# A change to a kernel

A Trainium2 kernel in raw Bass. Each change is traced through the code before it is run; then its result is given, and at the end why.

## The inputs

From the reference program:

~~~python
D_MODEL = 1024
BATCH = 1
SEQ = 1024
DEPTH = 1
DEC_BATCH = 8
DEC_SEQ = 4
PAST_LEN = 8192
PAGE_SIZE = 128
MIX_WIDTH = D_MODEL
POOL_WIDTH = MIX_WIDTH // 2
CONV_WIDTH = MIX_WIDTH - POOL_WIDTH
POOL_WINDOWS = (2, 4, 8, 16)
N_POOL_GROUPS = len(POOL_WINDOWS)
POOL_GROUP = POOL_WIDTH // N_POOL_GROUPS
POOL_STATE = max(POOL_WINDOWS) - 1
CONV_KERNEL = 31
CONV_STATE = CONV_KERNEL - 1
N_IN = POOL_WIDTH + 2 * CONV_WIDTH
PEER_HEADS = 8
PEER_KEY_DIM = 256
PEER_HALF = PEER_KEY_DIM // 2
N_KEYS = 128
N_EXPERTS = N_KEYS * N_KEYS
PEER_TOPK = 16
PEER_BLOCK = 128
N_MOD = 6
EPS = 1e-6
kernel_name = 'hybrid_pool_conformer_peer_adaln_step'
_drawn_inputs = setup_inputs
def setup_inputs(seed: int = 0) -> dict:
    key = jax.random.key(seed)
    ks = jax.random.split(key, 24)
    f32 = jnp.float32
    nrm = lambda k, shp, s: (jax.random.normal(k, shp, f32) * s).astype(f32)
    D = D_MODEL
    return {
        'x_prompt': nrm(ks[0], (BATCH, SEQ, D), 1.0),
        'x_sample': nrm(ks[1], (DEC_BATCH, DEC_SEQ, D), 1.0),
        'state_pool': nrm(ks[2], (DEPTH, DEC_BATCH, POOL_STATE, POOL_WIDTH), 1.0),
        'state_conv': nrm(ks[3], (DEPTH, DEC_BATCH, CONV_STATE, CONV_WIDTH), 0.5),
        'c_prompt': nrm(ks[4], (BATCH, D), 1.0),
        'c_sample': nrm(ks[5], (DEC_BATCH, D), 1.0),
        'w_ada': nrm(ks[6], (DEPTH, D, N_MOD * D), 0.5 * D ** -0.5),
        'b_ada': nrm(ks[7], (DEPTH, N_MOD * D), 0.02),
        'g_norm1': 1.0 + nrm(ks[8], (DEPTH, D), 0.05),
        'g_norm2': 1.0 + nrm(ks[9], (DEPTH, D), 0.05),
        'w_in': nrm(ks[10], (DEPTH, D, N_IN), D ** -0.5),
        'b_in': nrm(ks[11], (DEPTH, N_IN), 0.02),
        'w_pool': nrm(ks[12], (DEPTH, N_POOL_GROUPS, POOL_GROUP, POOL_GROUP), POOL_GROUP ** -0.5),
        'pool_scale': 1.0 + nrm(ks[13], (DEPTH, POOL_WIDTH), 0.1),
        'conv_w': nrm(ks[14], (DEPTH, CONV_KERNEL, 1, CONV_WIDTH), CONV_KERNEL ** -0.5),
        'conv_b': nrm(ks[15], (DEPTH, CONV_WIDTH), 0.02),
        'ln_g': 1.0 + nrm(ks[16], (DEPTH, CONV_WIDTH), 0.05),
        'ln_b': nrm(ks[17], (DEPTH, CONV_WIDTH), 0.02),
        'w_out': nrm(ks[18], (DEPTH, MIX_WIDTH, D), MIX_WIDTH ** -0.5),
        'b_out': nrm(ks[19], (DEPTH, D), 0.02),
        'w_query': nrm(ks[20], (DEPTH, D, PEER_HEADS * PEER_KEY_DIM), D ** -0.5),
        'sub_keys': nrm(ks[21], (DEPTH, PEER_HEADS, 2, N_KEYS, PEER_HALF), PEER_HALF ** -0.5),
        'u_table': nrm(ks[22], (DEPTH, N_EXPERTS, D), D ** -0.5),
        'v_table': nrm(ks[23], (DEPTH, N_EXPERTS, D), PEER_HEADS ** -0.5),
        'g_final': 1.0 + nrm(jax.random.fold_in(key, 99), (D,), 0.05),
    }
def setup_inputs(seed=0):
    import zlib
    import numpy as np
    out = dict(_drawn_inputs(seed))
    spreads = {}
    factors = {'g_norm2': 4.178,
     'b_in': 2.816,
     'pool_scale': 2.735,
     'conv_b': 8.0,
     'ln_g': 6.482,
     'ln_b': 21.447,
     'b_out': 6.887}
    for name, (base, spread) in spreads.items():
        noise = np.random.default_rng([zlib.crc32(name.encode()), seed]).standard_normal(out[name].shape)
        drawn = base * np.exp(spread * noise) if base else spread * noise
        out[name] = __import__('jax').numpy.asarray(drawn.astype(out[name].dtype))
    for name, factor in factors.items():
        out[name] = (out[name] * factor).astype(out[name].dtype)
    return out
~~~

## The kernel

This version passes the check below. Parts that the changes do not touch are left out, as marked.

~~~python
from contextlib import ExitStack
import concourse.bass as bass
from concourse import mybir
F32 = mybir.dt.float32
U32 = mybir.dt.uint32
ALU = mybir.AluOpType
ACT = mybir.ActivationFunctionType
AX = mybir.AxisListType.X
P = 128
D = 1024
KC = D // P
T = 1024
NB = T // P
NS = 8
TS = 4
S = NS * TS
NT = T + S
NR = 1 + NS
G = 4
WIN = [2, 4, 8, 16]
PS = 15
CK = 31
CS = CK - 1
GW = G * P
EPS = 1e-6
H = 8
K = 16
NKEY = 128
HALF = 512
CH = 4
NCH = P // CH
NSG = S // 4
PARTS = 4
PK = H * K // PARTS
PIECES = 6
NU = 6
NV = 6
# ... lines 38 to 47 stand in the diff
TILES = [("ada", n) for n in range(4)] + [("in", 0, m) for m in range(3)] + [("ada", n) for n in range(4, 10)]
TILES += [("out", 0, h) for h in range(2)] + [("q", 0, q) for q in range(PARTS)] + [("ada", 10), ("ada", 11)]
FIRST = len(TILES)
for g_ in range(1, NG):
    TILES += [("in", g_, m) for m in range(3)] + [("out", g_, h) for h in range(2)] + [("q", g_, q) for q in range(PARTS)]
TILE_NO = {t: i for i, t in enumerate(TILES)}
PLACE = [i % 3 if i < FIRST else (i - FIRST) % 2 for i in range(len(TILES))]
NTH = [sum(1 for j in range(i) if PLACE[j] == PLACE[i]) for i in range(len(TILES))]
BEFORE = [max([j for j in range(i) if PLACE[j] == PLACE[i]], default=None) for i in range(len(TILES))]
def rows(b):
    return P if b < NB else S
def query_no(part, b):
    g = GROUP_OF[b]
    return PARTS * sum(len(x) for x in GROUPS[:g]) + part * len(GROUPS[g]) + GROUPS[g].index(b)
def query_steps(todo):
    out = [("q", *todo[0]), ("s", *todo[0]), ("gap", 1)]
    for i, (part, b) in enumerate(todo):
        more = todo[i + 1:i + 2]
        out += [("top", part, b, 0)] + [("q", *x) for x in more] + [("top", part, b, 1), ("top", part, b, 2), ("top", part, b, 3)]
        out += [("s", *x) for x in more] + [("top", part, b, 4), ("top", part, b, 5)]
        if i and todo[i - 1][0] == PARTS - 1:
            out.append(("turn", todo[i - 1][1]))
    return out + [("gap", 1), ("turn", todo[-1][1])]
def mixer_steps(g):
    bs = GROUPS[g]
    out = [("state",), ("gap", 1)] if SB in bs else []
    for b in bs:
        out += [("xn", b), ("gap", 2), ("x", b)]
    out += [("gap", 2)] if SB in bs else []
    out += [("in", g, m, c) for m in range(3) for c in range(G)]
    out += [("conv", g, c, h) for c in range(G) for h in range(2)]
    out += [("pool", g, c) for c in range(G)]
    out += [("mean", g), ("gap", 2), ("var", g), ("gap", 1), ("silu", g), ("gap", 1)]
    for i, b in enumerate(bs):
        if b == SB:
            out += [("gap", 1), ("turn2", bs[i - 1]), ("out", b), ("gap", 3), ("norm", b)]
        else:
            out += [("out", b)] + ([("turn2", bs[i - 1])] if i else []) + [("gap", 1), ("norm", b), ("gap", 1)]
    return out + [("gap", 2), ("turn2", bs[-1])]
COST = {"state": 4, "xn": 3, "x": 2, "mean": 2, "var": 2, "silu": 2, "out": 14, "norm": 4, "turn2": 3, "q": 2, "s": 0.5, "top": 2.4,
        "turn": 0.5, "state_out": 2}
COST_BLOCK = {"in": 1.9, "conv": 3.6, "pool": 1.9}
def lay_out():
    slots = [[] for _ in range((NB + 1) * NCH)]
    def cost(i):
        if i[0] in COST_BLOCK:
            return COST_BLOCK[i[0]] * sum(rows(b) for b in GROUPS[i[1]]) / P
        return COST.get(i[0], 0)
    def spread(items, s0, s1):
        left, gaps, at, last = sum(cost(i) for i in items), sum(i[1] for i in items if i[0] == "gap"), float(s0), s0
        for i in items:
            if i[0] == "gap":
                gaps -= i[1]
                at = max(at, last + i[1])
                continue
            if i[0] in ("norm", "turn2") and int(at) % NCH >= NCH - 5:
                at = float(int(at) + NCH - int(at) % NCH)
            last = int(at)
            slots[last].append(i)
            at += cost(i) * max(s1 - at - gaps, 0) / left
            at = max(min(at, s1 - 0.01), last)
            left -= cost(i)
    spread([("top", part, 0, i) for part in range(1, PARTS) for i in range(PIECES)] + [("gap", 2), ("turn", 0)], 0, 17)
    for g in range(1, NG):
        mixer, queries = mixer_steps(g), query_steps([(part, b) for part in range(PARTS) for b in GROUPS[g]])
        if g == NG - 1:
            queries += [("gap", 2)] + [("state_out", s) for s in range(4)]
        spread(mixer + [("gap", 1)] + queries, *SPAN[g])
    return slots
def build(nc, x_prompt, x_sample, state_pool, state_conv, c_prompt, c_sample, w_ada, b_ada, g_norm1, g_norm2,
          w_in, b_in, w_pool, pool_scale, conv_w, conv_b, ln_g, ln_b, w_out, b_out, w_query, sub_keys,
          u_table, v_table, g_final, y_prompt, y_sample, pool_prompt, conv_prompt, pool_sample, conv_sample):
    x1_dram = nc.dram_tensor("x1_scratch", [NT, D], F32, kind="Internal").ap()
    h2_dram = nc.dram_tensor("h2_scratch", [NB + 1, P, D], F32, kind="Internal").ap()
    mod_dram = nc.dram_tensor("mod_scratch", [12, P, P], F32, kind="Internal").ap()
    with ExitStack() as ctx:
        def sb(name, shape, dt=F32):
            return ctx.enter_context(nc.sbuf_tensor(name, shape, dt))
        def sem(name):
            return ctx.enter_context(nc.semaphore(name))
        ps = [ctx.enter_context(nc.psum_tensor(f"bank{i}", [P, HALF], F32)) for i in range(8)]
        acc = ps[0:2]
        PAIR = ((2, 3), (4, 5))
        PROJ = (4, 5, 2, 3)
        ident = sb("ident", [P, P])
        mean_w = sb("mean_w", [P, P])
        ones1 = sb("ones1", [1, P])
        eps_c = sb("eps_c", [P, 1])
        sel = sb("sel", [P, S])
        iota = sb("iota", [P, K])
        inv = sb("inv", [P, G, 16])
        par = sb("par", [P, 36])
        bi, cb, lg, lb, psc, g1t = (par[:, a:z] for a, z in ((0, 12), (12, 16), (16, 20), (20, 24), (24, 28), (28, 36)))
        cw = sb("cw", [P, CK, G])
        modt = sb("modt", [P, 2, KC, NR])
        keyt = sb("keyt", [P, 2 * H, NKEY])
        wpn = sb("wpn", [P, G, P])
        wpw = sb("wpw", [P, G, P])
        gt1 = sb("gt1", [P, D])
        mod2 = sb("mod2", [P, 3, D])
        S2, A2, GT2 = range(3)
        gfin = sb("gfin", [P, D])
        wring = sb("wring", [P, 2, KC, HALF])
        hbuf = sb("hbuf", [P, 3 * D])
        h1t = hbuf[:, 0:KC * MAXN].rearrange("p (k n) -> p k n", k=KC)
        sq, rs = h1t[:, 0:G], h1t[:, G]
        bout = hbuf[0:1, 2 * D:3 * D]
        mixt = sb("mixt", [P, 2 * G, MAXN])
        mflat = mixt[:, :, :].rearrange("p k n -> p (k n)")
        h2t = [hbuf[:, i * D:(i + 1) * D].rearrange("p (k t) -> p k t", k=KC) for i in range(2)]
        h2t.append(mflat[:, 0:D].rearrange("p (k t) -> p k t", k=KC))
        st_out = mflat[0:S, 0:4 * GW].rearrange("p (s n) -> p s n", s=4)
        new_rows = h1t[:, 5:7].rearrange("p a n -> p (a n)")[:, 0:2 * G * S].rearrange("p (a g t) -> p a g t", a=2, g=G)
        zc = sb("zc", [P, G, CS + MAXP])
        zp = sb("zp", [P, G, PS + MAXP])
        zcs = sb("zcs", [P, G, NS, CS + TS])
        zps = sb("zps", [P, G, NS, PS + TS])
        dring = sb("dring", [P, 8, P])
        xr = sb("xr", [P, 2, D])
        sst = sb("sst", [P, 2, 4])
        u_ring = sb("u_ring", [P, NU, D])
        v_ring = sb("v_ring", [P, NV, D])
        h2 = sb("h2", [P, 2, D])
        y = sb("y", [P, D])
        scratch = sb("scratch", [P, D])
        st = sb("st", [P, 6])
        qt = sb("qt", [P, 4, P])
        s_sb = sb("s_sb", [P, 4, NKEY])
        work = sb("work", [P, 2 * K * K])
        comb, comb_rep, s_rep = work[:, 0:K * K], work[:, K * K:2 * K * K], work[:, K * K:K * K + NKEY]
        hot = work[:, :].rearrange("p (a b c) -> p a b c", a=2, b=K)
        sv = sb("sv", [P, 4, K])
        si = sb("si", [P, 4, K], U32)
        sif = sb("sif", [P, 4, K])
        fpos = sb("fpos", [P, 2, K], U32)
        fhalf = sb("fhalf", [P, 2, 2 * K], U32)
        fhalff = sb("fhalff", [P, 2, 2 * K])
        keyno = sb("keyno", [P, 2, 2, K])
        fv = sb("fv", [P, 2, K])
# ... lines 187 to 265 left out
        for s_, todo in enumerate(steps):
            for step in todo:
                if step[0] == "norm":
                    norm_phase[step[1]] = (s_ + DVE_LAG) // NCH
        normed = [sum(1 for b in norm_phase if norm_phase[b] <= p) for p in range(NB + 1)]
        turned = [sum(1 for s_ in range((p + 1) * NCH) for step in steps[s_] if step[0] == "turn") for p in range(NB + 1)]
        def norm_tile(b):
            return h2[:, (norm_phase[b] + 1) % 2]
        def cols(b):
            i = GROUPS[GROUP_OF[b]].index(b)
            return i * P, rows(b)
        def pair(b):
            return PAIR[GROUPS[GROUP_OF[b]].index(b) % 2]
        def prompt_cols(g):
            return P * sum(1 for b in GROUPS[g] if b < NB)
        def all_cols(g):
            return sum(rows(b) for b in GROUPS[g])
        def tile_used(i):
# ... lines 284 to 288 left out
            b = GROUPS[t[1]][-1]
            return (mix_ps, b + 1) if t[0] == "out" else (q_ps, query_no(t[2], b) + 1)
        XUSE = []
        for bs in GROUPS:
            XUSE += ([("state", 0), ("state", 1)] if SB in bs else []) + [("x", b) for b in bs] + [("x1", b) for b in bs]
            XUSE += [("fold", SB)] if SB in bs else []
        XNO = {use: i for i, use in enumerate(XUSE)}
        XDMAS = [1 if use[0] != "fold" else 4 for use in XUSE]
        transfers = [[] for _ in range((NB + 1) * NCH)]
        for s_, todo in enumerate(steps):
            for step in todo:
# ... lines 300 to 308 left out
                elif kind == "out":
# ... lines 310 to 313 left out
                    if b == SB:
                        transfers[s_ + 1].append(("xr", XNO["fold", SB]))
                    if b == GROUPS[g][-1]:
                        done = [("out", g, h) for h in range(2)]
                elif kind == "norm":
# ... lines 319 to 324 left out
                elif kind == "q" and step[2] == GROUPS[GROUP_OF[step[2]]][-1]:
# ... lines 326 to 336 left out
        def _(sp):
# ... lines 338 to 360 left out
            def xr_load(i):
# ... lines 362 to 377 left out
                elif use == "fold":
                    sp.wait_ge(x1_stored[SB % 2], 16 * (SB // 2 + 1))
# ... lines 380 to 481 left out
            for s, todo in enumerate(transfers):
# ... lines 483 to 499 left out
                p = s // NCH
                if s % NCH == NCH - 2 and p < NB:
                    h2_load(p + 1)
                if s % NCH == 3 and p >= 2:
# ... lines 504 to 516 left out
        def _(pool):
# ... lines 518 to 566 left out
            for p in range(NB + 1):
                for c in range(NCH):
# ... lines 569 to 574 left out
                    if p == 0 and c == NCH // 2:
# ... lines 576 to 581 left out
        def _(act):
# ... lines 583 to 595 left out
            def x_columns(b):
# ... lines 597 to 602 left out
                if b == SB:
# ... lines 604 to 650 left out
            def h2_columns(b):
                act.wait_ge(h2_ps, b + 1)
                i = GROUPS[GROUP_OF[b]].index(b)
# ... lines 654 to 737 left out
            for p in range(NB + 1):
                for c in range(NCH):
# ... lines 740 to 749 left out
                    for step in steps[p * NCH + c]:
# ... lines 751 to 771 left out
                        elif kind == "norm":
                            h2_root(step[1])
                        elif kind == "turn2":
# ... lines 775 to 786 left out
        def _(dve):
# ... lines 788 to 816 left out
            def sample_columns():
                t0, n = cols(SB)
                dve.wait_ge(xt_taken, SB + 1)
# ... lines 820 to 832 left out
            def glu(g, c):
# ... lines 834 to 838 left out
                if SB in GROUPS[g]:
# ... lines 840 to 880 left out
            def norm(b):
                x, h = xr_at("x1", b) if b < NB else xr_at("fold", SB), norm_tile(b)
                if b == SB:
                    xr_wait(dve, "fold", SB)
# ... lines 885 to 1042 left out
            norm(0)
# ... lines 1044 to 1048 left out
            for p in range(NB + 1):
                for c in range(NCH):
                    if p < NB or c < NSG:
                        chunk(p, c)
                    slot = p * NCH + c - DVE_LAG
                    for step in steps[slot] if slot >= 0 else []:
# ... lines 1055 to 1057 left out
                        elif kind == "xn":
                            g = GROUP_OF[step[1]]
                            if step[1] == GROUPS[g][0]:
                                halo(g)
                            norm_x(step[1])
                        elif kind == "x" and step[1] == SB:
# ... lines 1064 to 1072 left out
                        elif kind == "norm":
                            norm(step[1])
# ... lines 1075 to 1086 left out
                    if p == LAST and c == NCH - 1:
                        for q in range(4):
                            dve.tensor_copy(eids[q * S:(q + 1) * S, :], eid[q * S:(q + 1) * S, SB % RING, q * PK:(q + 1) * PK])
# ... lines 1090 to 1093 left out
        def _(pe):
# ... lines 1095 to 1111 left out
            def x_turned(b):
                pe.wait_ge(xn_ready, b + 1)
                n = rows(b)
                if SB in GROUPS[GROUP_OF[b]]:
                    pe.wait_ge(zs_ready, 1)
                if GROUPS[GROUP_OF[b]].index(b) == 2:
# ... lines 1118 to 1122 left out
            def project(g, m, c):
                w = tile("in", g, m)
                n = all_cols(g)
                if m == 0 and c == 0:
                    pe.wait_ge(xt_taken, GROUPS[g][-1] + 1)
                    if SB in GROUPS[g]:
# ... lines 1129 to 1136 left out
            def convolve(g, c, q0, q1):
                np = prompt_cols(g)
                if q0 == 0:
# ... lines 1140 to 1142 left out
                    if SB in GROUPS[g]:
# ... lines 1144 to 1146 left out
                for q in range(q0, q1):
                    pe.wait_ge(diag_ready, batch_no(g, c, q) + 1)
                    for j in range(4 * q, min(4 * q + 4, CK)):
                        last = pe.matmul(ps[2 + c % 2][:, 0:np], diag_at(g, c, j), zc[:, c, j:j + np], start=(j == 0), stop=(j == CK - 1))
                        if SB in GROUPS[g]:
# ... lines 1152 to 1154 left out
            def pool_out(g, c):
# ... lines 1156 to 1158 left out
                if SB in GROUPS[g]:
# ... lines 1160 to 1166 left out
                if SB in GROUPS[g]:
# ... lines 1168 to 1187 left out
            def mix(b):
                g = GROUP_OF[b]
                i = GROUPS[g].index(b)
# ... lines 1191 to 1210 left out
            def query(part, b):
                g = GROUP_OF[b]
                w, i = tile("q", g, part), query_no(part, b)
                if part == 0 and b == GROUPS[g][0]:
                    pe.wait_ge(h2t_ready, GROUPS[g][-1] + 1)
                h = h2t[GROUPS[g].index(b)]
# ... lines 1217 to 1267 left out
            def tokens(b, c):
# ... lines 1269 to 1273 left out
                n_rows = NCH if b < NB else NSG
# ... lines 1275 to 1327 left out
            for p in range(NB + 1):
                for c in range(NCH):
# ... lines 1330 to 1333 left out
                    for step in steps[p * NCH + c]:
# ... lines 1335 to 1351 left out
                        elif kind == "turn2":
# ... lines 1353 to 1384 left out
~~~

## The check

Each version is built for the chip and then run in the instruction-level simulator with its race detector on. The run must end, and the outputs must be finite and agree with the reference within bounds. A version can fail by a data race, a semaphore race, a deadlock, NaN or inf, wrong values, a read of memory that it has not written, or a refusal by the build. The simulator fills memory that was never written with NaN and refuses most reads of bytes that still belong to an earlier tile.

## Change 1, to the kernel above

~~~diff
--- before.py
+++ after.py
@@ -38,10 +38,10 @@
 RING = 5
 LAST = NB - 1
 SB = NB
-GROUPS = [[0], [1], [2, 3], [4, 5], [6, 7, SB]]
+GROUPS = [[0], [1, 2], [3, 4], [5, 6], [7, SB]]
 NG = len(GROUPS)
 GROUP_OF = {b: g for g, bs in enumerate(GROUPS) for b in bs}
-SPAN = [(0, NCH - 1), (0, NCH - 1), (NCH - 1, 2 * NCH - 1), (2 * NCH - 1, 4 * NCH - 2), (4 * NCH - 1, 6 * NCH - 2)]
+SPAN = [(0, NCH - 1), (0, NCH - 1), (NCH - 1, 3 * NCH - 2), (3 * NCH - 1, 5 * NCH - 2), (5 * NCH - 1, 7 * NCH - 2)]
 MAXP = 2 * P
 MAXN = MAXP + S
 W_IN, W_OUT, W_Q = (2, 1, 0), (0, 1), (0, 1, 2, 3)
~~~

### Trace

1. The diff, hunk by hunk.
 - `GROUPS` becomes [[0],[1,2],[3,4],[5,6],[7,SB]]. It alters `cols`, `pair`, `prompt_cols`, `all_cols`, `query_no`, `XUSE`, `BEFORE` users, the `h2t` index, the `zc` halo offsets and PSUM banks 2 to 5.
 - `SPAN` becomes (0,31), (31,94), (95,158), (159,222) for groups 1 to 4. It moves steps between slots, and with them `norm_phase`, `normed`, `turned` and `transfers`. No shape, semaphore or buffer is declared anew.

2. Is each block ready before its token phase? Block p is consumed from slot 32p. Group 1 ends below 31 and block 1 starts at 32; group 2 ends below 94 and block 3 starts at 96; group 3 ends below 158 against 160; group 4 ends below 222 against 224. The margins are at least the old ones (31/32, 63/64, 126/128, 190/192).

3. Do two blocks fit group 1's 31 slots? Cost is mixer 176.4 plus queries 136.2, with gaps of 17. By hand through `spread`: xn(1) at 0, x(1) at 2, xn(2) at 2, x(2) at 4, "in" from 4, conv from 6, mean at 9, var 11, silu 12, out(1) 13, norm(1) 14, out(2) 15, norm(2) 16, turn2(2) 18, first "q" 19, first "top" 20. Block 0's remaining tops and turn are spread over `0, 17`, so they stay below slot 17. Query numbers 0 to 3 therefore finish in order before 4 begins, and `qt` and `s_sb` are taken in the same sequence.

4. Can both norms of phase 0 clash in `h2`? `norm_tile` gives `(norm_phase[b] + 1) % 2`, tile 1 for both, while phase 0 tokens use tile 0. Old group 2 also had two norms in about one phase. `h2_load(1)` comes at slot 30, after slots 14 and 16. The lag `DVE_LAG` and the waits in `norm` are left out, but nothing here is a new shape of use.

5. Middle group 2, span (31,94): factor about 0.147. In from 35, conv to about 51, silu near 56, out(3) about 57. norm(3) lands near slot 59, 59 % 32 = 27, so the `NCH - 5` line pushes it to 64. Norms 3 and 4 then fall in phase 2, tile 1, against tokens in tile 0, with `h2_load(3)` at slot 94 into tile 1. Old group 3 had span (63,126), the same residues modulo 32, and both new middle groups repeat that layout.

6. Last group, cost about 280, gaps 24: state at 159, x(SB) near 164, conv to about 175, silu 180, out(7) 181, norm(7) 183, turn2(7) and out(8) 184. The fold load goes into slot 185. norm(8) would be near 187 (residue 27), so it moves to 192. The two norms split over phases 5 and 6, tiles 0 and 1; `normed` is computed from `norm_phase`, so the counts follow.

7. Does the `xr` sequence keep its parity? Groups 0 to 3 now use 2+4+4+4 = 14 entries; then state 14, 15, x 16, 17, x1 18, 19, fold 20. Previously x1 of SB was 19 and fold 20 as well. `x1_stored[SB % 2]` waits on 16*(8//2+1) = 80, which depends only on block numbers. The initial loads and trigger lines are left out.

8. SB now has index 1. `h2t[1]` is hbuf 1024..2047 instead of the mixt view. `new_rows` lies at 1440..1696, inside it; previously block 7 occupied that same `h2t[1]` through its queries, so rows surviving until state_out had to be written after them already. state_out follows all queries in `queries +=`, though the writer's wait is left out. `st_out` in mixt meets one user fewer.

9. PSUM: SB takes `PAIR[1]` and block 7 takes `PAIR[0]`, so out(8) uses another pair than out(7). The `index(b) == 2` branch in `x_turned` is now idle: with two members no third block reuses a pair within a group. Widths: `all_cols` is at most 256, last 128+32 = 160, below `MAXN` 288 and 512 per bank.

10. Halo: group 4 follows a 256-column group; group 2 now follows a 256-column group where it followed 128. `convolve` takes `prompt_cols(g)`; the copies in `halo` and the final prompt state are left out, so a fixed 256 there cannot be excluded.

11. Ring of 5 ids: blocks 5, 6, 7, 8 take slots 0, 1, 2, 3. Group 3 starts writing at slot 95 or later, after blocks 0 and 1; group 4 starts at 159, after blocks 2 and 3. The eids copy of SB runs at slot 255, well past 222.

12. Weighing: no printed line yields a fault. The riskiest access is the SB transpose into `h2t[1]` and the `new_rows` overlap, likely closed by the writer's wait, which is left out, with state_out placed after the queries. Residual doubt is in unseen group-specific lines. The forecast is a pass.

Verdict before the run: it passes the check (chance of passing: 77 in 100).

### Result

The version deadlocked.

~~~text
DeadlockException: Deadlock detected!
simulate(): machine quiescent with 5 timeline(s) still parked — deadlock:
  Core 0: DVE waits for SP, SP waits for PE, PE waits for DVE.
  Core 0: DVE is stuck at I-15437 (EventSemaphore, just before kernel.py:986): h2_in (Sem115) is 80 and must be >= 96. SP I-446 (DMACopy, kernel.py:405) would add 16, but comes 2 instructions after I-444, where SP is stuck; 2 more instructions would add to it.
  Core 0: SP is stuck at I-444 (EventSemaphore, just before kernel.py:405): h2_ps (Sem186) is 8 and must be >= 9. PE I-22675 (Matmult, kernel.py:1209) would add 1, but comes 20 instructions after I-22651, where PE is stuck.
  Core 0: PE is stuck at I-22651 (EventSemaphore, just before kernel.py:1265): act_ready (Sem201) is 5 and must be >= 6. DVE I-15448 (Drain, just before kernel.py:1007) would add 1, but comes 11 instructions after I-15437, where DVE is stuck; 3 more instructions would add to it.
  Core 0: PL is stuck at I-6328 (RegisterMove, just before kernel.py:553): u_free (Sem198) is 768 and must be >= 769. DVE I-25161 (ISA, kernel.py:986) would add 1, but comes 2 instructions after I-15437, where DVE is stuck; 287 more instructions would add to it.
  Core 0: ACT is stuck at I-10529 (EventSemaphore, just before kernel.py:682): act_ps (Sem202) is 5 and must be >= 6. PE I-22652 (Matmult, kernel.py:1265) would add 1, but comes 1 instruction after I-22651, where PE is stuck; 3 more instructions would add to it.
~~~

## Trying a fix

DVE needs `h2_in` 96, the sixth load; SP waits there for `h2_ps` 9. PE must pass `act_ready` 6, which DVE adds only past its wait, before reaching that ninth `turn2`. Recounting `spread` for the changed last group and `SPAN` (159, 222), total cost 280.2 and gaps 24: `turn2` of 7 at 183, `out` of SB ends at 185.931, gap 3 gives 186. Residue 26 escapes `NCH - 5`, so `norm` of SB stays at 186, probably phase 5; `turn2` reaches 188, residue 28, and moves to 192. `h2_load(6)` at slot 190 thus likely waits for work beyond the boundary that needs this load. A repair can keep norm and turn2 in one phase. An earlier cutoff for `norm` also covers intervening `out` steps; shifting `SPAN` cures only this layout.

~~~diff
--- before.py
+++ after.py
@@ -101,5 +101,5 @@
                 at = max(at, last + i[1])
                 continue
-            if i[0] in ("norm", "turn2") and int(at) % NCH >= NCH - 5:
+            if i[0] in ("norm", "turn2") and int(at) % NCH >= NCH - (8 if i[0] == "norm" else 5):
                 at = float(int(at) + NCH - int(at) % NCH)
             last = int(at)
~~~

Norm of SB moves from 186 to 192 and its turn2 to 194, before the load at slot 222. Norms 3 and 5 already moved at residue 27; norm 7 stays at residue 22, and group 1's norms lie near 14 and 16. Queries lose two slots but still end below 222. Left-out halo or final-state lines could hide a second fault; the load cycle itself is gone, so a pass is likely. Chance of passing: 79 in 100.

The patched version passed the check.

The pass confirms that an earlier cutoff for `norm` ends the deadlock with the new `GROUPS` and `SPAN` intact; the patched version was not run on a chip. The patch cures the fault. It moves the last turn2 and the start of the last group's queries two slots later each, so the queries have two slots fewer. The cutoff of 8 is a margin for the layouts here and does not test the pair: in a layout with longer steps between the two, a norm below the cutoff could still be parted from its turn2. A different last `SPAN` is another place, but no run tested it. The message shows the load that would bring `h2_in` to 96 waiting for `h2_ps` 9; the body of `h2_load` and the line in which PE adds that count are left out, so their names are read from the order of the steps.

## Why change 1 failed

The rule comes from the code and the message: a block's `turn2` must not fall in a later phase than the one in which `norm_phase` counts its `norm`, and `spread` tested each alone.

In the passing kernel norm(7) reached slot 155, residue 27, and moved to 160, so norm(8) and turn2(8) followed early in phase 5.

Three engines waiting on each other's semaphores would hang a chip too; not run.

The trace in hindsight. Step 6 went wrong: "norm(8) would be near 187 (residue 27), so it moves to 192". A rounded slot was used where one slot decides. Carrying `left`, `gaps` and `max(at, last + i[1])` through gives silu 179, out(7) 180, norm(7) 182, turn2(7) and out(8) 183, and the fold load 184. Its "The two norms split over phases 5 and 6, tiles 0 and 1" is false with it: both norms fall in phase 5, tile 0. The step also left turn2(8) unplaced, and no other step asked whether a norm and its turn2 straddle the phase boundary behind the `h2_load` at `NCH - 2`. The printed `spread`, `norm_phase`, `normed` and `norm_tile` showed that split for any `DVE_LAG` up to 5.

Step 2 compared only the ends of the spans. Step 6's remark that the `normed` counts "follow" closed nothing, because with norm(8) in phase 5 `normed` is 9 there, and 9 is the count of `h2_ps` for which the message shows SP waiting. Step 5's push of norm(3) from residue 27 to 64 recounts correctly. Step 12's "no printed line yields a fault" rested on step 6 and was false as well.

To carry over. When a change of `GROUPS` or `SPAN` moves paired steps in a computed schedule, compute the exact slot of each pair near a phase boundary, and check that the second step does not fall behind work that needs the buffer reload waiting for it.
